# A change to a kernel

A Trainium2 kernel in Tile. Each change is traced through the code before it is run; then its result is given, and at the end why.

## The inputs

From the reference program:

~~~python
D_MODEL = 1024
BATCH = 1
SEQ = 1024
DEPTH = 1
D_MIX = D_MODEL
HEAD_DIM = 64
D_ATTN = D_MIX // 2
D_CONV = D_MIX - D_ATTN
N_HEADS = D_ATTN // HEAD_DIM
N_KV_HEADS = 2
GQA_GROUP = N_HEADS // N_KV_HEADS
D_KV = N_KV_HEADS * HEAD_DIM
WINDOW = 128
BLOCK = WINDOW
CONV_WIDTH = 31
N_BUCKETS = 32
MAX_DISTANCE = 128
D_FF = 2816
FFN_CONV_WIDTH = 3
LN_EPS = 1e-5
DEEPNORM_ALPHA = (2.0 * DEPTH) ** 0.25
DEEPNORM_BETA = (8.0 * DEPTH) ** -0.25
Q_END = D_ATTN
K_END = Q_END + D_KV
V_END = K_END + D_KV
A_END = V_END + D_CONV
D_IN = A_END + D_CONV
kernel_name = "hybrid_swa_sink_conformer_convffn_deepnorm"
_first_inputs = setup_inputs
_narrow_inputs = setup_inputs
~~~

The reference program's inputs, by name, type and shape:

~~~text
x: float32 [1, 1024, 1024]
w_in: float32 [1, 1024, 1792]
b_in: float32 [1, 1792]
attn_sinks: float32 [1, 8]
rel_bias_table: float32 [32, 8]
conv_dw_w: float32 [1, 31, 512]
conv_dw_b: float32 [1, 512]
conv_ln_g: float32 [1, 512]
conv_ln_b: float32 [1, 512]
attn_out_gain: float32 [1, 512]
conv_out_gain: float32 [1, 512]
w_out: float32 [1, 1024, 1024]
b_out: float32 [1, 1024]
ln1_g: float32 [1, 1024]
ln1_b: float32 [1, 1024]
w_up: float32 [1, 1024, 5632]
ffn_dw_w: float32 [1, 3, 5632]
ffn_dw_b: float32 [1, 5632]
w_down: float32 [1, 2816, 1024]
ln2_g: float32 [1, 1024]
ln2_b: float32 [1, 1024]
~~~

## The kernel

This version passes the check below. Parts that the changes do not touch are left out, as marked.

~~~python
from contextlib import ExitStack
import math
import numpy as np
import concourse.bass as bass
import concourse.tile as tile
from concourse import mybir
from concourse._compat import with_exitstack
F32 = mybir.dt.float32
F32R = mybir.dt.float32r
AF = mybir.ActivationFunctionType
ALU = mybir.AluOpType
P = 128
S = 1024
D = 1024
KT = D // P
NH = 8
HD = 64
DA = 512
W = 128
NB = S // W
HALF = 512
TB = HALF // P
KW = 31
DFF = 2816
NC = DFF // P
NBUCKET = 32
EPS = 1e-5
ALPHA = 2.0 ** 0.25
NEG = -1e30
LINE = 384
GROUP = 2
ALONE = 6
SCRIPT = ('0hx00j0hxixxiiiacaaaaaaaaaaaaannnaaagaggqqgaaaqkqoAAAoAAAAAo'
          'ACAoAAllAANAAAANAlAlfNfAOOOfOffLLLLsffffsss')
SKEW = (1, 2, 5)
KOFF = (4, 5)
AHEAD = 1
LNM = (0, 0, 1, 1)
XM = (1, 1)
PT = {'x0': 'AT', 'x1': 'AS', 'glu0': 'AS', 'glu1': 'A', 'kv0': 'A', 'kv1': 'A', 'q0': 'A', 'q1': 'A', 'v0': 'T', 'v1': 'T',
      'joint': 'ATSACSYC',
      'tail': 'T', 'out0': 'A', 'out1': 'A', 'ln0': 'A', 'ln1': 'A', 'up0': 'AY', 'up1': 'AY', 'down0': 'SCY', 'down1': 'S'}
PS = {'A': 2, 'S': 2, 'T': 1, 'Y': 1, 'C': 2}
UNIT = 512
BASE = 384
D0 = 74
LANES = {
    'raw': [D0, D0 + 2, D0 + 4], 'wh': [D0 + i for i in range(6, 12)], 'wl': [D0 + i for i in range(12, 17)],
    'z': [D0 + i for i in (17, 18, 19)], 'cy': [D0 + i for i in range(20, 28)], 'p': [D0 + i for i in range(28, 32)],
    'hank': [D0 + i for i in range(28, 32)], 'bias': [D0 + i for i in range(32, 36)], 'sq': [D0 + 36],
    'nsum': [8, 9], 'nz': [10], 'nsq': [48, 49, 50, 51], 'ph': [52, 54],
    'bo': [D0 + 20], 'g1': [D0 + 22], 'b1': [D0 + 20],
    'oh': [16, 17, 18, 19, 20, 21], 'ol': [22, 23, 24, 25, 26, 27], 'or': [28, 30],
    'gh': [40, 41, 42, 43], 'gl': [44, 45, 46, 47],
}
LANES_NORM1 = {'nsum': [68, 69], 'nz': [70], 'nsq': [64, 65, 66, 67]}
LANES_OUT1 = {'bo': [32], 'oh': [48, 49, 50, 51, 52], 'ol': [53, 54, 55, 38, 39], 'or': [34, 36]}
LANES_FFN = {'gh': [D0 + i for i in range(28, 32)], 'gl': [D0 + i for i in range(24, 28)]}
LANES_JOINT = {'z': [D0 + i for i in (17, 18, 19, 36)],
               'ts': [D0 + i for i in (32, 33, 34)], 'u': [D0 + i for i in (20, 21, 22, 23)],
               'wl': [D0 + i for i in (12, 13, 14, 15, 16, 35)]}
FREE = [i for a in (0, 1, 2, 3, 5) for i in range(8 * a, 8 * a + 8)]
LANES_END = {'g2': [D0 + 32], 'b2': [D0 + 34], 'wl': [D0 + i for i in range(12, 17)], 'gh': FREE[0:6], 'gl': FREE[6:12], 'dh': FREE[12:24], 'dl': FREE[24:36]}
@with_exitstack
def hybrid_layer_kernel(
    ctx: ExitStack,
    tc: tile.TileContext,
    x, w_in, b_in, attn_sinks, rel_bias_table, conv_dw_w, conv_dw_b,
    conv_ln_g, conv_ln_b, attn_out_gain, conv_out_gain, w_out, b_out,
    ln1_g, ln1_b, w_up, ffn_dw_w, ffn_dw_b, w_down, ln2_g, ln2_b,
    c_mats, c_line, out,
):
    nc = tc.nc
    ps = ctx.enter_context(tc.tile_pool(name="ps", bufs=4, space=bass.MemoryType.PSUM))
    dr = ctx.enter_context(tc.tile_pool(name="dr", bufs=1, space=bass.MemoryType.DRAM))
    lanes = {k: list(v) for k, v in LANES.items()}
    turn = {}
    placed = {}
    def at(byte, shape, dt=F32, tag="t"):
        key = (byte, tuple(shape), dt)
        if key not in placed:
            placed[key] = nc.alloc_sbuf_tensor_at(f"{tag}_{len(placed)}", list(shape), dt, offset=BASE + byte)[:]
        return placed[key]
    def sbt(shape, tag, dt=F32):
        lane = lanes[tag]
        k = turn.get(tag, 0) % len(lane)
        turn[tag] = k + 1
        return at(lane[k] * 4 * UNIT, shape, dt, tag)
    def psA(shape=(P, 512)):
        return ps.tile(list(shape), F32, name="psA", tag="A", bufs=PS["A"])
    def psB(shape=(P, 512), tag="T"):
        return ps.tile(list(shape), F32, name="ps" + tag, tag=tag, bufs=PS[tag])
    ps_turn = {}
    def psk(key, shape=(P, 512)):
        tags = PT[key]
        k = ps_turn[key] = ps_turn.get(key, -1) + 1
        return psB(shape, tags[k % len(tags)])
    def f(ap):
        return ap.bitcast(F32)
# ... lines 100 to 102 left out
    def chain(first, last):
        if last_bulk[0] is not None:
            tc.add_manual_dep(first.ins, last_bulk[0].ins.name, order, reason="matrix products keep their order")
        last_bulk[0] = last
    last_tap = [None]
    def tap(i):
        if last_tap[0] is not None:
            tc.add_manual_dep(i.ins, last_tap[0].ins.name, order, reason="one convolution tap at a time")
        last_tap[0] = i
    def load(dst, src):
        i = nc.sync.dma_start(out=dst, in_=src).ins
        if last_load[0] is not None:
            tc.add_manual_dep(i, last_load[0].name, order, reason="loads keep their order")
        last_load[0] = i
    tiny = at(111 * 4 * UNIT, [P, 408], F32, "tiny")
    rings, top = {}, [0]
    def ring(tag, w, n):
        if tag not in rings:
            rings[tag] = [top[0], 0, n]
            top[0] += w * n
        r = rings[tag]
        o = r[0] + r[1] % r[2] * w
        r[1] += 1
        return tiny[:, o:o + w]
    HC = 4 * (KW - 1 + HALF)
    def hconv_area(H):
        return at((56 + 8 * H) * 4 * UNIT, [P, 4, KW - 1 + HALF], F32, "hconv")
    def early(o, n, parts=P):
        return at(56 * 4 * UNIT + 4 * (HC + o), [P, n], F32, "early")[0:parts, :]
# ... lines 132 to 148 left out
    def r128(ap):
        return ap.rearrange("(r c) -> r c", c=P)
# ... lines 151 to 155 left out
    nc.vector.memset(pr3, 0.0)
    def head_rows(dst, src):
        for g in range(2):
            nc.scalar.dma_start(
                out=dst[:, g * HD:(g + 1) * HD],
                in_=src[g * 256:(g + 1) * 256].rearrange("(i d) -> i d", d=HD))
# ... lines 162 to 172 left out
    def parameters():
        tp = psB()
        for i, pr in enumerate((pr1, pr2, pr3)):
            nc.tensor.transpose(out=tp[:, i * P:(i + 1) * P], in_=pr, identity=ident)
        nc.vector.tensor_copy(out=par, in_=tp[:, 0:3 * P].rearrange("p (i c) -> p i c", c=P))
        nc.vector.tensor_scalar(out=bq8, in0=par[:, 0, 0:4], scalar1=-0.125, scalar2=None, op0=ALU.mult)
    def pcol(t, i):
        return par[:, t, i:i + 1]
    bk, bv = pcol(0, 4), pcol(0, 5)
    ba = [pcol(0, 6 + i) for i in range(4)]
    bg = [pcol(0, 10 + i) for i in range(4)]
    cdb = [pcol(0, 14 + i) for i in range(4)]
    clg = [pcol(0, 18 + i) for i in range(4)]
    clb = [pcol(0, 22 + i) for i in range(4)]
    gain = [pcol(0, 26 + i) for i in range(8)]
    fdb = [pcol(0, 34 + i) for i in range(2 * NC)]
    fw = [[pcol(2, i) for i in range(2 * NC)], [pcol(2, 44 + i) for i in range(2 * NC)],
          [pcol(0, 78 + i) for i in range(2 * NC)]]
    def cdw(k, c):
        return pcol(1, k * 4 + c)
    def split_part(part, tags=("wh", "wl")):
        n, m = part.shape[1], part.shape[2]
        h = sbt([P, n, m], tags[0], F32R)
        nc.scalar.copy(out=h, in_=part)
        l = sbt([P, n, m], tags[1], F32R)
        nc.gpsimd.tensor_tensor(out=l, in0=part, in1=f(h), op=ALU.subtract)
        return [h[:, j, :] for j in range(n)], [l[:, j, :] for j in range(n)]
    def split_weights(src_dma, shape=(P, KT, P), tags=("wh", "wl", "raw")):
        raw = sbt(list(shape), tags[2])
        for dst, src in src_dma(raw):
            load(dst, src)
        n = shape[1]
        hs, ls = [], []
        for k in range(2):
            h, l = split_part(raw[:, k * n // 2:(k + 1) * n // 2, :], tags)
            hs += h
            ls += l
        return hs, ls
    def cols(w, c0):
        wv = w.rearrange("(kt p) m -> p kt m", p=P)
        return lambda raw: [(raw, wv[:, :, c0:c0 + P])]
    def qcols(i):
        def g(raw):
            r = []
            for k in range(2):
                c0 = k * 256 + i * HD
                r.append((raw[:, :, k * HD:(k + 1) * HD],
                          w_in.rearrange("(kt p) m -> p kt m", p=P)[:, :, c0:c0 + HD]))
            return r
        return g
    def mm3(o, wh, wl, xh, xl):
        m = []
        for kt in range(KT):
            m.append(nc.tensor.matmul(out=o, lhsT=wh[kt], rhs=xh[kt], start=kt == 0, stop=False))
            m.append(nc.tensor.matmul(out=o, lhsT=wh[kt], rhs=xl[kt], start=False, stop=False))
        for kt in range(KT):
            m.append(nc.tensor.matmul(out=o, lhsT=wl[kt], rhs=xh[kt], start=False, stop=kt == KT - 1))
        chain(m[0], m[-1])
    def transpose_split(src, xh, xl, t, key):
        for q in range(2):
            b = psk(key)
            for k in range(4):
                kt = q * 4 + k
                nc.tensor.transpose(out=b[:, k * P:(k + 1) * P], in_=src[:, kt * P:(kt + 1) * P], identity=ident)
            bv_ = b.rearrange("p (k t) -> p k t", t=P)
            hd = xh[q][:, :, t * P:(t + 1) * P]
            nc.scalar.copy(out=hd, in_=bv_)
            nc.vector.tensor_tensor(out=xl[q][:, :, t * P:(t + 1) * P], in0=bv_, in1=f(hd), op=ALU.subtract)
    def bcast_row(v, tag):
        t = sbt([P, D], tag)
        load(t, v.partition_broadcast(P))
        return t
    def rsqrt_eps(out_, in_, n, tag="rv"):
        v = ring(tag, 4, 4)
        nc.vector.tensor_scalar(out=v[:, 0:n], in0=in_, scalar1=EPS, scalar2=None, op0=ALU.add)
        nc.gpsimd.tensor_tensor(out=out_, in0=v[:, 0:n], in1=mhalf[:, 0:n], op=ALU.pow)
    def row_stats(r):
        st = ring("st", 12, 2).rearrange("p (a b) -> p a b", a=2)
        for i in range(2):
            nc.vector.bn_stats(out=st[:, i, :], in_=r[:, i * 512:(i + 1) * 512])
        mv = ring("mv", 2, 2)
        nc.vector.bn_aggr(out=mv, in_=st.rearrange("p a b -> p (a b)"))
        rstd = ring("rstd", 1, 2)
        rsqrt_eps(rstd, mv[:, 1:2], 1)
        return mv, rstd
    def layer_norm_rows(r, g, b, H):
        mv, rstd = row_stats(r)
        if LNM[H]:
            nc.vector.scalar_tensor_tensor(out=r, in0=r, scalar=mv[:, 0:1], in1=g, op0=ALU.subtract, op1=ALU.mult)
            nc.vector.scalar_tensor_tensor(out=r, in0=r, scalar=rstd, in1=b, op0=ALU.mult, op1=ALU.add)
        else:
            nc.vector.tensor_scalar(out=r, in0=r, scalar1=mv[:, 0:1], scalar2=rstd, op0=ALU.subtract, op1=ALU.mult)
            nc.gpsimd.tensor_tensor(out=r, in0=r, in1=g, op=ALU.mult)
            nc.vector.tensor_tensor(out=r, in0=r, in1=b, op=ALU.add)
    xT = {}
# ... lines 268 to 270 left out
    yA, yC, sA, sC = {}, {}, {}, {}
    x1T = {}
    acc = {}
    def area(i):
        return at(i * 4 * 4 * UNIT, [P, 4, HALF], F32R, "x")
    def pair(i):
        return area(2 * i), area(2 * i + 1)
    kt_ = at(36 * 4 * UNIT, [P, 2, S], F32R, "kh")
    kh, kl = kt_[:, 0, :], kt_[:, 1, :]
    def load_x(H):
        (h0, l0), (h1, l1) = pair(2 * H), pair(2 * H + 1)
        xT[H] = ((h0, h1), (l0, l1))
        for t in range(TB):
            xr = sbt([P, D], "raw")
            r0 = (H * TB + t) * P
            load(xr, x[r0:r0 + P, :])
            transpose_split(xr, (h0, h1), (l0, l1), t, "x%d" % H)
            yield
    def glu(H, c):
        xh, xl = [[x_[kt // 4][:, kt % 4, :] for kt in range(KT)] for x_ in xT[H]]
        wa = split_weights(cols(w_in, 768 + c * P))
        pa = psk("glu%d" % H)
        mm3(pa, *wa, xh, xl)
        wg = split_weights(cols(w_in, 1280 + c * P))
        pg = psk("glu%d" % H)
        mm3(pg, *wg, xh, xl)
        sg = sbt([P, HALF], "z")
# ... lines 298 to 305 left out
    def proj_kv(H):
        xh, xl = [[x_[kt // 4][:, kt % 4, :] for kt in range(KT)] for x_ in xT[H]]
        w = split_weights(cols(w_in, 512))
        p = psk("kv%d" % H)
        mm3(p, *w, xh, xl)
        kf = sbt([P, HALF], "z")
        nc.scalar.activation(out=kf, in_=p, func=AF.Identity, bias=bk, scale=1.0)
        sl = slice(H * HALF, (H + 1) * HALF)
        nc.scalar.copy(out=kh[:, sl], in_=kf)
        nc.gpsimd.tensor_tensor(out=kl[:, sl], in0=kf, in1=f(kh[:, sl]), op=ALU.subtract)
        w = split_weights(cols(w_in, 640))
        p = psk("kv%d" % H)
        mm3(p, *w, xh, xl)
        vf = sbt([P, HALF], "z")
        nc.scalar.activation(out=vf, in_=p, func=AF.Identity, bias=bv, scale=1.0)
        b = psk("v%d" % H)
        for t in range(TB):
            nc.tensor.transpose(out=b[:, t * P:(t + 1) * P], in_=vf[:, t * P:(t + 1) * P], identity=ident)
        vp_ = []
        for t in range(TB):
            v = at(((32 if H == 0 else 48) + t) * 4 * UNIT, [P, 2, 2, P], F32R, "vpad")
            nc.gpsimd.memset(f(v), 0.0)
            for g in range(2):
                cs = slice(g * HD, (g + 1) * HD)
                src = b[:, t * P + g * HD:t * P + (g + 1) * HD]
                nc.scalar.copy(out=v[:, 0, g, cs], in_=src)
                nc.vector.tensor_tensor(out=v[:, 1, g, cs], in0=src, in1=f(v[:, 0, g, cs]), op=ALU.subtract)
            vp_.append(v)
        vp[H] = vp_
    def proj_q(H):
        xh, xl = [[x_[kt // 4][:, kt % 4, :] for kt in range(KT)] for x_ in xT[H]]
        qh, ql = pair(5 if H == 0 else 0)
        qT[H] = (qh, ql)
        for i in range(4):
            w = split_weights(qcols(i))
            p = psk("q%d" % H)
            mm3(p, *w, xh, xl)
            qf = sbt([P, HALF], "z")
            nc.scalar.activation(out=qf, in_=p, func=AF.Identity, bias=bq8[:, i:i + 1], scale=-0.125)
            nc.scalar.copy(out=qh[:, i, :], in_=qf)
            nc.gpsimd.tensor_tensor(out=ql[:, i, :], in0=qf, in1=f(qh[:, i, :]), op=ALU.subtract)
            yield
    def conv_pair(H, c0, dst):
        KO = KOFF[H]
        extra = {}
        for i, c in enumerate((c0, c0 + 1)):
            for k in range(KO):
                slot = 2 * i if k == 0 else 1
                prod = at(64 * 4 * UNIT + 4 * (HC + slot * HALF), [P, HALF], F32, "cp")
                nc.scalar.mul(out=prod, in_=hconv[H, c][:, k:k + HALF], mul=cdw(k, c))
                if k == 0:
                    extra[c] = prod
                else:
                    nc.gpsimd.tensor_tensor(out=extra[c], in0=extra[c], in1=prod, op=ALU.add)
        chains = {c: psB(tag="C") for c in (c0, c0 + 1)}
        for k in range(KW - 1, KO - 1, -1):
            for c in (c0, c0 + 1):
                src = hconv[H, c][:, k:k + HALF]
                if k == KW - 1:
                    tap(nc.vector.tensor_scalar(out=chains[c], in0=src, scalar1=cdw(k, c), scalar2=cdb[c],
                                                op0=ALU.mult, op1=ALU.add))
                else:
                    to = dst[c] if k == KO else chains[c]
                    tap(nc.vector.scalar_tensor_tensor(out=to, in0=src, scalar=cdw(k, c), in1=chains[c],
                                                       op0=ALU.mult, op1=ALU.add))
            if k % 8 == 0:
                yield
        for c in (c0, c0 + 1):
            nc.gpsimd.tensor_tensor(out=dst[c], in0=dst[c], in1=extra[c], op=ALU.add)
    def conv(H):
        y = [sbt([P, HALF], "cy") for c in range(4)]
        for c0 in (0, 2):
            yield from conv_pair(H, c0, y)
        cyt[H] = y
    def conv_norm(H):
        y = cyt[H]
        mean = psB(tag="C")
        sums = [sbt([P, HALF], "nsum") for _ in range(2)]
        for i in range(2):
            nc.gpsimd.tensor_tensor(out=sums[i], in0=y[2 * i], in1=y[2 * i + 1], op=ALU.add)
        nc.gpsimd.tensor_tensor(out=sums[0], in0=sums[0], in1=sums[1], op=ALU.add)
        nc.tensor.matmul(out=mean, lhsT=ones, rhs=sums[0], start=True, stop=True)
        var = psB((P, 4), "C")
        sqs = []
        for c in range(4):
            nc.vector.tensor_tensor(out=y[c], in0=y[c], in1=mean, op=ALU.subtract)
            sq = sbt([P, HALF], "nsq")
            nc.scalar.square(out=sq, in_=y[c])
            sqs.append(sq)
        yield
        for t in range(TB):
            for c in range(4):
                nc.tensor.matmul(out=var[:, t:t + 1], lhsT=sqs[c][:, t * P:(t + 1) * P], rhs=ones[:, 0:1],
                                 start=c == 0, stop=c == 3)
        rstd = ring("crstd", 4, 2)
        rsqrt_eps(rstd, var, 4, "nrv")
        dg = sbt([P, TB, P], "nz")
        for t in range(TB):
            nc.vector.tensor_scalar(out=dg[:, t, :], in0=ident, scalar1=rstd[:, t:t + 1], scalar2=None, op0=ALU.mult)
        rb = psB(tag="C")
        nc.tensor.matmul(out=rb, lhsT=ones1, rhs=dg, start=True, stop=True)
        yield
        yh, yl = [[a[:, c, :] for c in range(4)] for a in pair(1)]
        sqs = []
        for c in range(4):
            nc.vector.tensor_tensor(out=y[c], in0=y[c], in1=rb, op=ALU.mult)
            nc.scalar.activation(out=y[c], in_=y[c], func=AF.Silu, bias=clb[c], scale=clg[c])
            nc.scalar.mul(out=yh[c], in_=y[c], mul=gain[4 + c])
            nc.vector.scalar_tensor_tensor(out=yl[c], in0=y[c], scalar=gain[4 + c], in1=f(yh[c]),
                                           op0=ALU.mult, op1=ALU.subtract)
            sq = sbt([P, HALF], "nsq")
            nc.scalar.square(out=sq, in_=y[c])
            sqs.append(sq)
        ms = psB((P, 4), "C")
        for t in range(TB):
            for c in range(4):
                nc.tensor.matmul(out=ms[:, t:t + 1], lhsT=sqs[c][:, t * P:(t + 1) * P], rhs=ones[:, 0:1],
                                 start=c == 0, stop=c == 3)
        s = ring("sC", 4, 2)
        rsqrt_eps(s, ms, 4, "nrv")
        yC[H] = (yh, yl)
        sC[H] = s
        yield
    def attn(H):
        bias = bias_t[0]
        s = ring("sA", 4, 2)
        sA[H] = s
        yp, pts, phs, sqs, sms = {}, {}, {}, {}, {}
        units = [(t, g, pr) for t in range(TB) for g in range(2) for pr in range(2)]
        def front(u):
            t, g, pr = u
            b = H * TB + t
# ... lines 438 to 440 left out
            ks = slice(k0, k0 + 2 * P)
            lo = P if b == 0 else 0
            nk = 2 * P - lo
            sc = psB((P, 2, 2 * W), "S")
            pt = sbt([P, 2, 2 * W], "p")
            if pr == 0:
                sms[t, g] = ring("sm", 12, 4)
            m, es, den = [sms[t, g][:, 4 * k:4 * k + 4] for k in range(3)]
            for i in range(2):
                for n, (a, c) in enumerate(((qh, kh), (qh, kl), (ql, kh))):
                    nc.tensor.matmul(out=sc[:, i, :], lhsT=a[gs, 2 * pr + i, :], rhs=c[gs, ks],
                                     start=n == 0, stop=n == 2)
            h0 = g * 4 + pr * 2
            for i in range(2):
                h, j = h0 + i, 2 * pr + i
                nc.vector.tensor_tensor_reduce(
                    out=pt[:, i, lo:], in0=sc[:, i, 0:nk], in1=bias[h0 // 2][:, i, lo:], op0=ALU.add, op1=ALU.min,
                    scale=1.0, scalar=nsink[:, h:h + 1], accum_out=m[:, j:j + 1])
            for i in range(2):
                h, j = h0 + i, 2 * pr + i
                nc.scalar.activation(out=pt[:, i, lo:], in_=pt[:, i, lo:], func=AF.Exp, bias=m[:, j:j + 1],
                                     scale=-1.0, accum_out=den[:, j:j + 1])
# ... lines 463 to 485 left out
        def back(u):
# ... lines 487 to 502 left out
            if (g, pr) == (1, 1):
# ... lines 504 to 513 left out
                yA[b] = (yh, yl)
        def tail(t):
            ms = psk("tail", (P, 4))
            for i in range(4):
                nc.tensor.matmul(out=ms[:, 0:1], lhsT=sqs[t][:, i * P:(i + 1) * P], rhs=ones[:, 0:1],
                                 start=i == 0, stop=i == 3)
            rsqrt_eps(s[:, t:t + 1], ms[:, 0:1], 1)
        n = len(units)
        m0, b0, t0 = SKEW
        for k in range(n + t0):
# ... lines 524 to 531 left out
            yield
    def wout_rows(c0, q0):
        def g(raw):
            r = []
            for j in range(4):
                c = c0 + j
                if c < 4:
                    for k in range(2):
                        rows = slice(k * 256 + c * HD, k * 256 + (c + 1) * HD)
                        r.append((raw[k * HD:(k + 1) * HD, j, :], w_out[rows, q0:q0 + 256]))
            if c0 >= 4:
                r = [(raw, w_out[c0 * P:(c0 + 4) * P, q0:q0 + 256].rearrange("(c p) n -> p c n", p=P))]
            return r
        return g
    def split_wout(c0, q0):
        return split_weights(wout_rows(c0, q0), (P, 4, 256), ("oh", "ol", "or"))
    cyt = {}
    bias_t = {}
    def out_proj(H):
        ych, ycl = yC[H]
        bo = bcast_row(b_out, "bo")
        for t in range(TB):
            b = H * TB + t
            a = at((56 + 2 * b) * 4 * UNIT, [P, D], F32, "acc")
            acc[b] = a
            load(a, x[b * P:(b + 1) * P, :])
            if XM[H]:
                nc.vector.scalar_tensor_tensor(out=a, in0=a, scalar=ALPHA, in1=bo, op0=ALU.mult, op1=ALU.add)
            else:
                nc.scalar.mul(out=a, in_=a, mul=ALPHA)
                nc.gpsimd.tensor_tensor(out=a, in0=a, in1=bo, op=ALU.add)
        for q in range(4):
            wa = split_wout(0, q * 256)
            wc = split_wout(4, q * 256)
            for t in range(TB):
                b = H * TB + t
                cs = slice(q * 256, (q + 1) * 256)
                yah, yal = yA[b]
                ts_ = slice(t * P, (t + 1) * P)
                pa = psk("out%d" % H, (P, 2, 256))
                m = []
                for c in range(4):
                    m.append(nc.tensor.matmul(out=pa[:, 0, :], lhsT=yah[:, c, :], rhs=wa[0][c], start=c == 0, stop=False))
                    m.append(nc.tensor.matmul(out=pa[:, 0, :], lhsT=yah[:, c, :], rhs=wa[1][c], start=False, stop=False))
                    m.append(nc.tensor.matmul(out=pa[:, 0, :], lhsT=yal[:, c, :], rhs=wa[0][c], start=False, stop=c == 3))
                for c in range(4):
                    m.append(nc.tensor.matmul(out=pa[:, 1, :], lhsT=ych[c][:, ts_], rhs=wc[0][c], start=c == 0, stop=False))
                    m.append(nc.tensor.matmul(out=pa[:, 1, :], lhsT=ych[c][:, ts_], rhs=wc[1][c], start=False, stop=False))
                    m.append(nc.tensor.matmul(out=pa[:, 1, :], lhsT=ycl[c][:, ts_], rhs=wc[0][c], start=False, stop=c == 3))
                if H == 0:
                    chain(m[0], m[-1])
                a = acc[b][:, cs]
                nc.vector.scalar_tensor_tensor(out=a, in0=pa[:, 0, :], scalar=sA[H][:, t:t + 1], in1=a,
                                               op0=ALU.mult, op1=ALU.add)
                nc.vector.scalar_tensor_tensor(out=a, in0=pa[:, 1, :], scalar=sC[H][:, t:t + 1], in1=a,
                                               op0=ALU.mult, op1=ALU.add)
            yield
    def ln1(H, g, b):
        (h0, l0), (h1, l1) = [pair(i) for i in ((2, 3) if H == 0 else (4, 6))]
        xh, xl = (h0, h1), (l0, l1)
        x1T[H] = (xh, xl)
        for t in range(TB):
            a = acc[H * TB + t]
            layer_norm_rows(a, g, b, H)
            transpose_split(a, xh, xl, t, "ln%d" % H)
            nc.scalar.mul(out=a, in_=a, mul=ALPHA)
            yield
    def up_branch(H, u):
        xh, xl = [[x_[kt // 4][:, kt % 4, :] for kt in range(KT)] for x_ in x1T[H]]
        w = split_weights(cols(w_up, u * P))
        p = psk("up%d" % H)
        mm3(p, *w, xh, xl)
        z = sbt([P, HALF], "z")
        nc.scalar.activation(out=z, in_=p, func=AF.Identity, bias=fdb[u], scale=fw[2][u])
        if H == 0:
            nc.vector.tensor_copy(out=carry[:, u, :], in_=p[:, HALF - 2:HALF])
        nc.vector.scalar_tensor_tensor(out=z[:, 1:], in0=p[:, 0:HALF - 1], scalar=fw[1][u], in1=z[:, 1:],
                                       op0=ALU.mult, op1=ALU.add)
        nc.vector.scalar_tensor_tensor(out=z[:, 2:], in0=p[:, 0:HALF - 2], scalar=fw[0][u], in1=z[:, 2:],
                                       op0=ALU.mult, op1=ALU.add)
        if H == 1:
            nc.vector.scalar_tensor_tensor(out=z[:, 0:1], in0=carry[:, u, 1:2], scalar=fw[1][u], in1=z[:, 0:1],
                                           op0=ALU.mult, op1=ALU.add)
            nc.vector.scalar_tensor_tensor(out=z[:, 0:2], in0=carry[:, u, :], scalar=fw[0][u], in1=z[:, 0:2],
                                           op0=ALU.mult, op1=ALU.add)
        return z
    def up(H, c):
        zg = up_branch(H, c)
        nc.scalar.activation(out=zg, in_=zg, func=AF.Silu)
        zu = up_branch(H, NC + c)
        nc.vector.tensor_tensor(out=zu, in0=zu, in1=zg, op=ALU.mult)
        gh, gl = sbt([P, HALF], "gh", F32R), sbt([P, HALF], "gl", F32R)
        nc.scalar.copy(out=gh, in_=zu)
        nc.vector.tensor_tensor(out=gl, in0=zu, in1=f(gh), op=ALU.subtract)
        return gh, gl
    def wdown(c, tags=("wh", "wl", "raw")):
        return split_weights(lambda raw: [(raw.rearrange("p k m -> p (k m)"), w_down[c * P:(c + 1) * P, :])],
                             (P, 2, HALF), tags)
    def down(H, gs, ws, after=None, key=None, together=1):
        units = [(t, ch) for t in range(TB) for ch in range(2)]
        n = len(gs)
        for u0 in range(0, len(units), together):
            block = units[u0:u0 + together]
            p = [psk(key or "down%d" % H) for _ in block]
            m = []
            for j in range(n):
                gh, gl = gs[j]
                for o, (t, ch) in zip(p, block):
                    tsl = slice(t * P, (t + 1) * P)
                    wh, wl = [w[ch] for w in ws[j]]
                    m.append(nc.tensor.matmul(out=o, lhsT=gh[:, tsl], rhs=wh, start=j == 0, stop=False))
                    m.append(nc.tensor.matmul(out=o, lhsT=gh[:, tsl], rhs=wl, start=False, stop=False))
                    m.append(nc.tensor.matmul(out=o, lhsT=gl[:, tsl], rhs=wh, start=False, stop=j == n - 1))
            if key is not None:
                chain(m[0], m[-1])
            for o, (t, ch) in zip(p, block):
                asl = acc[H * TB + t][:, ch * 512:(ch + 1) * 512]
                nc.vector.tensor_tensor(out=asl, in0=o, in1=asl, op=ALU.add)
                if after is not None and ch == 1:
                    after(t)
    def ffn(H, cs):
        for c0 in range(0, len(cs), GROUP):
            group = cs[c0:c0 + GROUP]
            gs = []
            for c in group:
                gs.append(up(H, c))
                yield
            ws = [wdown(c) for c in group]
            down(H, gs, ws)
            yield
    left = {}
    turns = [0]
    sums = {n: [[a[:, k, :] for k in range(4)] for a in pair(i)] for n, i in ((1, 5), (3, 0), (2, 1), (4, 2))}
    def add(o, *terms):
        (x0, s0), (x1, s1) = terms[0], terms[1]
        nc.vector.tensor_tensor(out=o, in0=x0, in1=x1, op=ALU.add if s1 > 0 else ALU.subtract)
        for x_, s_ in terms[2:]:
            nc.vector.tensor_tensor(out=o, in0=o, in1=x_, op=ALU.add if s_ > 0 else ALU.subtract)
    def keep(n, k, o):
        h, l = [x_[k] for x_ in sums[n]]
        nc.scalar.copy(out=h, in_=o)
        nc.gpsimd.tensor_tensor(out=l, in0=o, in1=f(h), op=ALU.subtract)
    def left_sums():
        a1h, a1l = x1T[1]
        a2h, a2l = x1T[0]
        o = {}
        for k in range(4):
            p1h, p1l, p2h, p2l = [[f(a[i][:, k, :]) for i in range(2)] for a in (a1h, a1l, a2h, a2l)]
            for n in (1, 3, 2):
                o[n] = sbt([P, HALF], "u")
                if n == 1:
                    add(o[n], (p2h[0], 1), (p2h[1], 1), (p2l[0], 1), (p2l[1], 1))
                elif n == 3:
                    add(o[n], (p1h[0], 1), (p2h[0], -1), (p1l[0], 1), (p2l[0], -1))
                else:
                    add(o[n], (o[1], 1), (p1h[0], -1), (p1l[0], -1))
                keep(n, k, o[n])
            yield
    def last_sum():
        a1h, a1l = x1T[1]
        a2h, a2l = x1T[0]
        for k in range(4):
            o = sbt([P, HALF], "u")
            s2h, s2l = [f(x_[k]) for x_ in sums[2]]
            add(o, (f(a1h[1][:, k, :]), 1), (s2h, -1), (f(a1l[1][:, k, :]), 1), (s2l, -1))
            keep(4, k, o)
        def ks(a):
            return [a[:, k, :] for k in range(4)]
        left.update({1: (ks(a1h[0]), ks(a1l[0])), 2: (ks(a1h[1]), ks(a1l[1])), 3: sums[4], 4: (ks(a2h[1]), ks(a2l[1])),
                     5: sums[1], 6: sums[2], 7: sums[3]})
    def product(o, n, w):
        wh, wl = w
        xh, xl = left[n]
        m = []
        for k in range(4):
            m.append(nc.tensor.matmul(out=o, lhsT=wh[k], rhs=xh[k], start=k == 0, stop=False))
            m.append(nc.tensor.matmul(out=o, lhsT=wh[k], rhs=xl[k], start=False, stop=False))
        for k in range(4):
            m.append(nc.tensor.matmul(out=o, lhsT=wl[k], rhs=xh[k], start=False, stop=k == 3))
        chain(m[0], m[-1])
    def conv3(src, u, before):
        z = sbt([P, HALF], "z")
        nc.scalar.activation(out=z, in_=src, func=AF.Identity, bias=fdb[u], scale=fw[2][u])
        nc.vector.scalar_tensor_tensor(out=z[:, 1:], in0=src[:, 0:HALF - 1], scalar=fw[1][u], in1=z[:, 1:],
                                       op0=ALU.mult, op1=ALU.add)
        nc.vector.scalar_tensor_tensor(out=z[:, 2:], in0=src[:, 0:HALF - 2], scalar=fw[0][u], in1=z[:, 2:],
                                       op0=ALU.mult, op1=ALU.add)
        if before is not None:
# ... lines 720 to 724 left out
    def gated(zg, zu, o):
        nc.scalar.activation(out=o, in_=zg, func=AF.Silu)
        nc.vector.tensor_tensor(out=o, in0=zu, in1=o, op=ALU.mult)
        gh, gl = sbt([P, HALF], "gh", F32R), sbt([P, HALF], "gl", F32R)
        nc.scalar.copy(out=gh, in_=o)
        nc.vector.tensor_tensor(out=gl, in0=o, in1=f(gh), op=ALU.subtract)
        return gh, gl
    def joint_up(c):
        raws = []
        for u in (c, NC + c):
            raw = sbt([P, KT, P], "raw")
            for dst, src in cols(w_up, u * P)(raw):
                load(dst, src)
            raws.append(raw)
        (b11, b21), (b12, b22) = [(r[:, 0:4, :], r[:, 4:8, :]) for r in raws]
        def tsum(x0, x1):
            t = sbt([P, 4, P], "ts")
            nc.gpsimd.tensor_tensor(out=t, in0=x0, in1=x1, op=ALU.subtract)
            return t
        def prod(n, b):
            o = psk("joint")
            product(o, n, split_part(b))
            return o
        def usum(o, x0, x1):
            nc.vector.tensor_tensor(out=o, in0=x0, in1=x1, op=ALU.add)
        c11, c12, c21 = [sbt([P, HALF], "u") for _ in range(3)]
        p1 = prod(1, b11)
        nc.scalar.copy(out=c11, in_=p1)
# ... lines 753 to 768 left out
        nc.scalar.copy(out=last, in_=p5[:, HALF - 2:])
# ... lines 770 to 778 left out
    def halo(z, before, u):
        nc.vector.scalar_tensor_tensor(out=z[:, 0:1], in0=before[:, HALF - 1:], scalar=fw[1][u], in1=z[:, 0:1],
                                       op0=ALU.mult, op1=ALU.add)
        nc.vector.scalar_tensor_tensor(out=z[:, 0:2], in0=before[:, HALF - 2:], scalar=fw[0][u], in1=z[:, 0:2],
                                       op0=ALU.mult, op1=ALU.add)
    def joint(cs, between):
        for c0 in range(0, len(cs), GROUP):
            group = cs[c0:c0 + GROUP]
            gs = [joint_up(c) for c in group]
            if c0 + GROUP >= len(cs):
                between()
            ws = [wdown(c) for c in group]
            for H in range(2):
                down(H, [g[H] for g in gs], ws, None, "joint", 4)
    def finish(H, t, g, b):
        a = acc[H * TB + t]
        layer_norm_rows(a, g, b, 2 + H)
        r0 = (H * TB + t) * P
        nc.scalar.dma_start(out=out[r0:r0 + P, :], in_=a)
# ... lines 798 to 803 left out
        c0, c1 = slice(0, 512), slice(512, D)
# ... lines 805 to 813 left out
    def ffn_last(H, gs, cs, g, b):
        gs = gs + [up(H, c) for c in cs[len(gs):]]
        ws = [wdown(c, ("dh", "dl", "raw")) for c in cs]
        def after(t):
            (finish if t < TB - 1 else finish_last)(H, t, g, b)
        down(H, gs, ws, after)
    def drain(*gens):
        gens = list(gens)
        while gens:
            for g in list(gens):
                try:
                    next(g)
                except StopIteration:
                    gens.remove(g)
    def rel_line():
# ... lines 829 to 839 left out
        dline = dr.tile([NH, LINE], F32, name="dline")
# ... lines 841 to 843 left out
        for h2 in range(NH // 2):
            hank.append(sbt([P, 2, 2 * W], "hank"))
            nc.scalar.dma_start(
                out=hank[h2],
                in_=bass.AP(tensor=dl.tensor, offset=dl.offset + 2 * h2 * LINE, ap=[[1, P], [LINE, 2], [1, 2 * W]]))
        return hank
    def rel_spread(hank):
        bias = []
        for h2 in range(NH // 2):
            bp = psB()
            nc.tensor.matmul(out=bp, lhsT=flip, rhs=hank[h2], start=True, stop=True)
            bias.append(sbt([P, 2, 2 * W], "bias"))
            nc.scalar.copy(out=bias[h2].rearrange("p h k -> p (h k)"), in_=bp)
        return bias
    def glus(H):
        for c in range(4):
            glu(H, c)
            yield
    alone, both = list(range(ALONE)), list(range(ALONE, NC))
    def once(step):
        step()
        yield
    def line_bias():
        hank = rel_line()
        yield
        bias_t[0] = rel_spread(hank)
        yield
    norm1 = []
    def first_norm():
        norm1.extend((bcast_row(ln1_g, 'g1'), bcast_row(ln1_b, 'b1')))
        yield from ln1(0, *norm1)
    def second_conv_norm():
        lanes.update(LANES_NORM1)
        yield from conv_norm(1)
    def second_out():
        lanes.update(LANES_OUT1)
        for i, _ in enumerate(out_proj(1)):
            if i == 1:
                lanes.update(LANES_FFN)
            yield
    def second_norm():
        lanes.update(LANES_JOINT)
        yield from ln1(1, *norm1)
    steps = {'0': glus(0), 'h': line_bias(), 'j': once(lambda: proj_kv(0)), 'i': proj_q(0), 'x': load_x(1),
             'c': conv(0), 'a': attn(0), 'n': conv_norm(0), 'g': glus(1), 'k': once(lambda: proj_kv(1)),
             'q': proj_q(1), 'A': attn(1), 'o': out_proj(0), 'l': first_norm(), 'C': conv(1),
             'N': second_conv_norm(), 'f': ffn(0, alone), 'O': second_out(), 'L': second_norm(),
             's': left_sums()}
    drain(load_x(0))
    parameters()
    for k in SCRIPT:
        if k in 'cC':
            drain(steps[k])
        else:
            next(steps[k], None)
    drain(*steps.values())
    last_sum()
    first = []
    def between():
        lanes.update(LANES_END)
        first.extend(up(1, c) for c in alone[:AHEAD])
    joint(both, between)
    g2, b2 = bcast_row(ln2_g, 'g2'), bcast_row(ln2_b, 'b2')
    for t in range(TB):
        finish(0, t, g2, b2)
    ffn_last(1, first, alone, g2, b2)
_INS = ['x', 'w_in', 'b_in', 'attn_sinks', 'rel_bias_table', 'conv_dw_w', 'conv_dw_b', 'conv_ln_g', 'conv_ln_b',
        'attn_out_gain', 'conv_out_gain', 'w_out', 'b_out', 'ln1_g', 'ln1_b', 'w_up', 'ffn_dw_w', 'ffn_dw_b',
        'w_down', 'ln2_g', 'ln2_b']
def _constants():
    mats = np.stack([np.eye(P, dtype=np.float32), np.fliplr(np.eye(P, dtype=np.float32))])
    line = np.zeros((NBUCKET + 1, LINE), np.float32)
    for s in range(LINE):
        d = 2 * W - 1 - s
        if 0 <= d < W:
            half = NBUCKET // 2
            b = d if d < half else min(half + int(math.log(d / half) / math.log(W / half) * (NBUCKET - half)), NBUCKET - 1)
            line[b, s] = 1.0
        else:
            line[NBUCKET, s] = NEG
    return mats, line
def kernel(**inputs):
# ... lines 926 to 931 left out
    for name in _INS + ['c_mats', 'c_line']:
        if name == 'c_mats':
            a = mats
        elif name == 'c_line':
            a = line
        else:
            a = np.ascontiguousarray(given[name])
            if name != 'rel_bias_table':
                a = a.reshape(a.shape[1:])
        arrays[f"in_{name}"] = a
        args.append(nc.dram_tensor(f"in_{name}", a.shape, mybir.dt.from_np(a.dtype), kind="ExternalInput").ap())
    args.append(nc.dram_tensor("out_0", (S, D), F32, kind="ExternalOutput").ap())
    nc.alloc_sbuf_tensor("held", [P, (BASE - 384) // 4 + 111 * UNIT + 408], F32)
# ... lines 945 to 949 left out
~~~

## The check

Each version is built for the chip and then run in the instruction-level simulator with its race detector on. The run must end, and the outputs must be finite and agree with the reference within bounds. A version can fail by a data race, a semaphore race, a deadlock, NaN or inf, wrong values, a read of memory that it has not written, or a refusal by the build. The simulator fills memory that was never written with NaN and refuses most reads of bytes that still belong to an earlier tile. Tile gives a tile its slot at its first write; tiles of one tag take their slots in the order in which the code first writes them, while other ready work may be reordered; a deadlock over slots is found when the kernel is built.

## Change 1, to the kernel above

~~~diff
--- before.py
+++ after.py
@@ -31,7 +31,7 @@
 GROUP = 2
 ALONE = 6
 SCRIPT = ('0hx00j0hxixxiiiacaaaaaaaaaaaaannnaaagaggqqgaaaqkqoAAAoAAAAAo'
-          'ACAoAAllAANAAAANAlAlfNfAOOOfOffLLLLsffffsss')
+          'ACAoAAllAANAAAANAlAlfNfAOOOfsOsssffLLLLffff')
 SKEW = (1, 2, 5)
 KOFF = (4, 5)
 AHEAD = 1
@@ -39,7 +39,7 @@
 XM = (1, 1)
 PT = {'x0': 'AT', 'x1': 'AS', 'glu0': 'AS', 'glu1': 'A', 'kv0': 'A', 'kv1': 'A', 'q0': 'A', 'q1': 'A', 'v0': 'T', 'v1': 'T',
       'joint': 'ATSACSYC',
-      'tail': 'T', 'out0': 'A', 'out1': 'A', 'ln0': 'A', 'ln1': 'A', 'up0': 'AY', 'up1': 'AY', 'down0': 'SCY', 'down1': 'S'}
+      'tail': 'T', 'out0': 'A', 'out1': 'A', 'ln0': 'A', 'ln1': 'TC', 'sum1': 'T', 'up0': 'AY', 'up1': 'AY', 'down0': 'SCY', 'down1': 'S'}
 PS = {'A': 2, 'S': 2, 'T': 1, 'Y': 1, 'C': 2}
 UNIT = 512
 BASE = 384
@@ -57,8 +57,7 @@
 LANES_OUT1 = {'bo': [32], 'oh': [48, 49, 50, 51, 52], 'ol': [53, 54, 55, 38, 39], 'or': [34, 36]}
 LANES_FFN = {'gh': [D0 + i for i in range(28, 32)], 'gl': [D0 + i for i in range(24, 28)]}
 LANES_JOINT = {'z': [D0 + i for i in (17, 18, 19, 36)],
-               'ts': [D0 + i for i in (32, 33, 34)], 'u': [D0 + i for i in (20, 21, 22, 23)],
-               'wl': [D0 + i for i in (12, 13, 14, 15, 16, 35)]}
+               'ts': [D0 + i for i in (32, 33, 34)], 'u': [D0 + i for i in (20, 21, 22, 23)]}
 FREE = [i for a in (0, 1, 2, 3, 5) for i in range(8 * a, 8 * a + 8)]
 LANES_END = {'g2': [D0 + 32], 'b2': [D0 + 34], 'wl': [D0 + i for i in range(12, 17)], 'gh': FREE[0:6], 'gl': FREE[6:12], 'dh': FREE[12:24], 'dl': FREE[24:36]}
 @with_exitstack
@@ -229,8 +228,10 @@
             m.append(nc.tensor.matmul(out=o, lhsT=wl[kt], rhs=xh[kt], start=False, stop=kt == KT - 1))
         chain(m[0], m[-1])
     def transpose_split(src, xh, xl, t, key):
+        banks = []
         for q in range(2):
             b = psk(key)
+            banks.append(b)
             for k in range(4):
                 kt = q * 4 + k
                 nc.tensor.transpose(out=b[:, k * P:(k + 1) * P], in_=src[:, kt * P:(kt + 1) * P], identity=ident)
@@ -238,6 +239,7 @@
             hd = xh[q][:, :, t * P:(t + 1) * P]
             nc.scalar.copy(out=hd, in_=bv_)
             nc.vector.tensor_tensor(out=xl[q][:, :, t * P:(t + 1) * P], in0=bv_, in1=f(hd), op=ALU.subtract)
+        return banks
     def bcast_row(v, tag):
         t = sbt([P, D], tag)
         load(t, v.partition_broadcast(P))
@@ -593,8 +595,10 @@
         for t in range(TB):
             a = acc[H * TB + t]
             layer_norm_rows(a, g, b, H)
-            transpose_split(a, xh, xl, t, "ln%d" % H)
+            banks = transpose_split(a, xh, xl, t, "ln%d" % H)
             nc.scalar.mul(out=a, in_=a, mul=ALPHA)
+            if H == 1:
+                other_sums(t, *[b.rearrange("p (k t) -> p k t", t=P) for b in banks])
             yield
     def up_branch(H, u):
         xh, xl = [[x_[kt // 4][:, kt % 4, :] for kt in range(KT)] for x_ in x1T[H]]
@@ -661,40 +665,42 @@
             yield
     left = {}
     turns = [0]
-    sums = {n: [[a[:, k, :] for k in range(4)] for a in pair(i)] for n, i in ((1, 5), (3, 0), (2, 1), (4, 2))}
-    def add(o, *terms):
-        (x0, s0), (x1, s1) = terms[0], terms[1]
-        nc.vector.tensor_tensor(out=o, in0=x0, in1=x1, op=ALU.add if s1 > 0 else ALU.subtract)
-        for x_, s_ in terms[2:]:
-            nc.vector.tensor_tensor(out=o, in0=o, in1=x_, op=ALU.add if s_ > 0 else ALU.subtract)
-    def keep(n, k, o):
-        h, l = [x_[k] for x_ in sums[n]]
+    area_of = {1: 5, 3: 0, 2: 1, 4: 2}
+    sums = {n: [[a[:, k, :] for k in range(4)] for a in pair(i)] for n, i in area_of.items()}
+    last_f = at((D0 + 32) * 4 * UNIT, [P, 4, HALF], F32, "lastf")
+    def part(x_, t):
+        return x_[:, :, t * P:(t + 1) * P]
+    def into(o, x0, x1, op):
+        nc.vector.tensor_tensor(out=o, in0=x0, in1=x1, op=op)
+    def split_to(h, l, o):
         nc.scalar.copy(out=h, in_=o)
-        nc.gpsimd.tensor_tensor(out=l, in0=o, in1=f(h), op=ALU.subtract)
-    def left_sums():
-        a1h, a1l = x1T[1]
-        a2h, a2l = x1T[0]
-        o = {}
+        into(l, o, f(h), ALU.subtract)
+    def first_sums():
+        (h0, h1), (l0, l1) = x1T[0]
         for k in range(4):
-            p1h, p1l, p2h, p2l = [[f(a[i][:, k, :]) for i in range(2)] for a in (a1h, a1l, a2h, a2l)]
-            for n in (1, 3, 2):
-                o[n] = sbt([P, HALF], "u")
-                if n == 1:
-                    add(o[n], (p2h[0], 1), (p2h[1], 1), (p2l[0], 1), (p2l[1], 1))
-                elif n == 3:
-                    add(o[n], (p1h[0], 1), (p2h[0], -1), (p1l[0], 1), (p2l[0], -1))
-                else:
-                    add(o[n], (o[1], 1), (p1h[0], -1), (p1l[0], -1))
-                keep(n, k, o[n])
+            o = psk("sum1")
+            into(o, f(h0[:, k, :]), f(h1[:, k, :]), ALU.add)
+            into(o, o, f(l0[:, k, :]), ALU.add)
+            into(o, o, f(l1[:, k, :]), ALU.add)
+            split_to(*[x_[k] for x_ in sums[1]], o)
             yield
+    def other_sums(t, b0, b1):
+        (h0, h1), (l0, l1) = [[f(part(a, t)) for a in x_] for x_ in x1T[0]]
+        into(b0, b0, h0, ALU.subtract)
+        into(b0, b0, l0, ALU.subtract)
+        split_to(*[part(a, t) for a in pair(area_of[3])], b0)
+        into(b0, h1, b0, ALU.subtract)
+        into(b0, b0, l1, ALU.add)
+        s2h, s2l = [part(a, t) for a in pair(area_of[2])]
+        split_to(s2h, s2l, b0)
+        into(b1, b1, f(s2h), ALU.subtract)
+        into(part(last_f, t), b1, f(s2l), ALU.subtract)
     def last_sum():
         a1h, a1l = x1T[1]
         a2h, a2l = x1T[0]
         for k in range(4):
-            o = sbt([P, HALF], "u")
-            s2h, s2l = [f(x_[k]) for x_ in sums[2]]
-            add(o, (f(a1h[1][:, k, :]), 1), (s2h, -1), (f(a1l[1][:, k, :]), 1), (s2l, -1))
-            keep(4, k, o)
+            split_to(*[x_[k] for x_ in sums[4]], last_f[:, k, :])
+        lanes['wl'] = [D0 + i for i in (12, 13, 14, 15, 16, 35)]
         def ks(a):
             return [a[:, k, :] for k in range(4)]
         left.update({1: (ks(a1h[0]), ks(a1l[0])), 2: (ks(a1h[1]), ks(a1l[1])), 3: sums[4], 4: (ks(a2h[1]), ks(a2l[1])),
@@ -888,7 +894,7 @@
              'c': conv(0), 'a': attn(0), 'n': conv_norm(0), 'g': glus(1), 'k': once(lambda: proj_kv(1)),
              'q': proj_q(1), 'A': attn(1), 'o': out_proj(0), 'l': first_norm(), 'C': conv(1),
              'N': second_conv_norm(), 'f': ffn(0, alone), 'O': second_out(), 'L': second_norm(),
-             's': left_sums()}
+             's': first_sums()}
     drain(load_x(0))
     parameters()
     for k in SCRIPT:
~~~

### Trace

1. The diff, hunk by hunk.
 - SCRIPT: the four `s` steps move before `LLLL`.
 - PT: `ln1` goes from `A` to `TC`; new key `sum1` on `T`.
 - LANES_JOINT: loses its six-lane `wl`.
 - `transpose_split`: returns its two PSUM tiles.
 - `ln1`: for H == 1 calls `other_sums` with those tiles.
 - Sums: `add`, `keep` and `left_sums` go; `first_sums`, `other_sums`, `split_to`, `into`, `part` and `last_f` (SBUF units 106 to 109) come. `last_sum` only splits `last_f`, then sets six `wl` lanes.
 - Steps: `'s'` maps to `first_sums()`.

2. Step counts. The tail is `...lAlfNfAOOOfsOsssffLLLLffff`. `A` occurs 8 times in the first string and 13 in the second, 21 in all, equal to `n + t0` = 16 + 5. `O` occurs four times, matching q = 0..3, and the fourth comes before `L`. `l` occurs four times, all before the first `s`. `f` occurs 9 times: three groups of two, each two `up` steps and one `down` step. No generator starts before its data has been emitted.

3. Is `x1T[0]` complete when `first_sums` reads it? `first_norm` runs `ln1(0)`, which fills `pair(2)`, `pair(3)` (units 16 to 31) over t = 0..3, one per `l`. The first `s` comes later. `(h0, h1), (l0, l1) = x1T[0]` matches `x1T[H] = (xh, xl)`.

4. Does `sums[1]` overwrite something live? `pair(5)` is areas 10 and 11, units 40 to 47. `qT[0]` was there, then `yA` of the first half, but `attn(0)` and `out_proj(0)` are over. The early lanes `'gh': [40, 41, 42, 43]` and `'gl': [44..47]` hold the first two `up` results. The third `f`, just before the first `s`, is the `down` that reads them. The second `O` (i == 1) has already installed LANES_FFN, so later `gh`/`gl` sit at 102 to 105 and 98 to 101. The `s` writes follow all those reads in code order and Tile orders the WAR pair. Out-projection lanes are 32 to 39 and 48 to 55, also disjoint. Moving `s` one `f` earlier would have broken this; here it holds.

5. `sums[3]` is `pair(0)`, units 0 to 7, holding `qT[1]` and then the `yA` that `attn(1)` leaves in its place; `out_proj(1)` reads it until the fourth `O`, before `L`. `sums[2]` is `pair(1)`, units 8 to 15, holding `yC[1]`; `out_proj(1)` reads it until the fourth `O`, before `L`. The new first write at t = 0 of `L` is after both.

6. `last_f`: 4 × 512 floats from unit 106 cover 106 to 109.
 - `bias` is there, last read by `attn(1)`.
 - `ts` (106 to 108) is used only in `joint_up`, after `last_sum`.
 - The old `wl` lane `D0 + 35` = 109 would have clobbered slice k = 3 in the `ffff` steps after `L`; the diff removes it from LANES_JOINT and restores it after the split calls of `last_sum`.
 - `g2` and `b2` load after `joint`.
 - `z` at 110 and `tiny` at 111 stay outside.

7. With five `wl` lanes during the last `f` steps, is a live weight lost? A `wdown` group keeps 2 chunks × 2 parts = 4 tiles, within five. An `up` keeps two. At the switch to six no emitted-later reader of an old tile exists, and the counter then walks consecutive lanes, so four stay distinct. The removed `u` calls number 12 + 4 = 16, a multiple of four, so the `u` phase is unchanged.

8. PSUM slots. Tags total 2+2+1+1+2 = 8 banks. In `L` at t = 0, `psk("ln1")` gives `T` for q = 0 and `C` for q = 1; t = 1..3 repeat, since two calls advance by two. `T` has one buffer: `b0(1)` waits for the last access of `b0(0)`, the `split_to` for `sums[2]`. That needs `x1T[0]`, ACT and DVE, behind PE work that is traced before it. Can `b1` block `b0`? `b1(t)` is last read after `s2h`, `s2l`, which come from `b0(t)`, first written before `b1(t)`. `C` has two buffers; `down0` takes its `C` tile for the next group after all four. No `T` tile is requested between obtaining `b0` and finishing it. No cycle. The four `sum1` tiles also finish one at a time.

9. Operand legality. `into(o, f(h0..), f(h1..))`: two SBUF inputs, both from partition 0, fp32 PSUM output. Every later `into` has at most one PSUM input: `o,l0`; `o,l1`; `b0,h0`; `b0,l0`; `h1,b0`; `b0,l1`; `b1,s2h`; `b1,s2l`; and `o,f(h)` in `split_to`. The subtraction in `split_to` is on `nc.vector`; the removed `keep` used GPSIMD, which could not read PSUM, and no GPSIMD instruction now touches these banks. Outputs `h` and `l` stay F32R, so the products' operand types are the same. Shapes: `b0` viewed `[128, 4, 128]`, `part(a, t)` `[128, 4, 128]`. Writes are 4-byte, as the Trainium skill's PSUM page requires.

10. In-place change of `b0` and its neighbours. `transpose_split` emits ACT copy `hd` and DVE `xl` reads first; the DVE `b0 -= h0` follows, a WAR against ACT in the same bank, and Tile serializes same-bank accesses within a tensor. The same holds for `split_to(..., b0)` before `into(b0, h1, b0)`. The next owner of the bank writes by transpose or a matmul with `start`, so DVE-written data is not accumulated onto. `nc.scalar.mul(out=a...)` alters SBUF `a` only; `b0`/`b1` already hold the unscaled transposes.

11. Values. Write A for the second half of the sequence and B for the first. `b0` = A0 − B0h − B0l = A0 − B0: old sum 3. Then B1h − b0 + B1l = B0 + B1 − A0: old sum 2. `last_f` = A1 − s2h − s2l: old sum 4 before its split. Sum 1 = B0 + B1 with both low parts. Signs agree in all four; only rounding order differs. At t = 0 columns 0 to 127 are written, at t = 3 columns 384 to 511, so `last_f` is full before `last_sum`.

12. `sums[4]` in `pair(2)` (units 16 to 23) overwrites B0; its readers, `up(0)` and both sum routines, are emitted before, after `drain`. `left[4]` uses `pair(3)`, untouched. The names `add` and `keep` have no printed use left; `joint_up` is partly left out and defines its own `usum` and `tsum`, so nothing is concluded there.

13. Weighing: no printed line gives a fault. The riskiest new access is the early write of `sums[1]` over units 40 to 47 while `ffn(0)` has pending `gh`/`gl`; the third `f` before the first `s`, with LANES_FFN installed at the second `O`, closes it. Next is `last_f` against `wl` lane 109, closed by setting that lane inside `last_sum`. The forecast is a pass.

Verdict before the run: it passes the check (chance of passing: 88 in 100).

### Result

The version passed the check. It also gave the right result on a Trainium2 chip.

## Why change 1 passed

A near version read memory that it had not written, or went out of bounds:

~~~text
RuntimeError: Attempt to read data for sbuf tensor x_7_88 (id: 14) accessed memory that's potentially conflicting with
  - gh_107_3419 (line 81, id: 114)
~~~

From that version to this one (the hunks that bear on the fault; 6 others are left out):

~~~diff
--- before.py
+++ after.py
@@ -32,5 +32,5 @@
 ALONE = 6
 SCRIPT = ('0hx00j0hxixxiiiacaaaaaaaaaaaaannnaaagaggqqgaaaqkqoAAAoAAAAAo'
-          'ACAoAAllAANAAAANAlAlfNfAOOOfOffLLLLffff')
+          'ACAoAAllAANAAAANAlAlfNfAOOOfsOsssffLLLLffff')
 SKEW = (1, 2, 5)
 KOFF = (4, 5)
@@ -596,5 +598,6 @@
             banks = transpose_split(a, xh, xl, t, "ln%d" % H)
             nc.scalar.mul(out=a, in_=a, mul=ALPHA)
-            (first_sums if H == 0 else other_sums)(t, *[b.rearrange("p (k t) -> p k t", t=P) for b in banks])
+            if H == 1:
+                other_sums(t, *[b.rearrange("p (k t) -> p k t", t=P) for b in banks])
             yield
     def up_branch(H, u):
@@ -663,39 +666,39 @@
     left = {}
     turns = [0]
-    sums = {n: [[a[:, k, :] for k in range(4)] for a in pair(i)] for n, i in ((1, 5), (3, 0), (2, 1), (4, 2))}
     area_of = {1: 5, 3: 0, 2: 1, 4: 2}
+    sums = {n: [[a[:, k, :] for k in range(4)] for a in pair(i)] for n, i in area_of.items()}
+    last_f = at((D0 + 32) * 4 * UNIT, [P, 4, HALF], F32, "lastf")
     def part(x_, t):
         return x_[:, :, t * P:(t + 1) * P]
-    def keep(n, t, o):
-        h, l = [part(a, t) for a in pair(area_of[n])]
-        nc.scalar.copy(out=h, in_=o)
-        nc.vector.tensor_tensor(out=l, in0=o, in1=f(h), op=ALU.subtract)
     def into(o, x0, x1, op):
         nc.vector.tensor_tensor(out=o, in0=x0, in1=x1, op=op)
-    def first_sums(t, b0, b1):
-        xh, xl = x1T[0]
-        into(b1, b1, f(part(xh[0], t)), ALU.add)
-        into(b1, b1, f(part(xl[0], t)), ALU.add)
-        keep(1, t, b1)
-    last_f = at((D0 + 32) * 4 * UNIT, [P, 4, HALF], F32, "lastf")
+    def split_to(h, l, o):
+        nc.scalar.copy(out=h, in_=o)
+        into(l, o, f(h), ALU.subtract)
+    def first_sums():
+        (h0, h1), (l0, l1) = x1T[0]
+        for k in range(4):
+            o = psk("sum1")
+            into(o, f(h0[:, k, :]), f(h1[:, k, :]), ALU.add)
+            into(o, o, f(l0[:, k, :]), ALU.add)
+            into(o, o, f(l1[:, k, :]), ALU.add)
+            split_to(*[x_[k] for x_ in sums[1]], o)
+            yield
     def other_sums(t, b0, b1):
-        xh, xl = x1T[0]
-        into(b0, b0, f(part(xh[0], t)), ALU.subtract)
-        into(b0, b0, f(part(xl[0], t)), ALU.subtract)
-        keep(3, t, b0)
-        into(b0, f(part(xh[1], t)), b0, ALU.subtract)
-        into(b0, b0, f(part(xl[1], t)), ALU.add)
-        keep(2, t, b0)
-        s2h, s2l = [f(part(a, t)) for a in pair(area_of[2])]
-        into(b1, b1, s2h, ALU.subtract)
-        into(part(last_f, t), b1, s2l, ALU.subtract)
+        (h0, h1), (l0, l1) = [[f(part(a, t)) for a in x_] for x_ in x1T[0]]
+        into(b0, b0, h0, ALU.subtract)
+        into(b0, b0, l0, ALU.subtract)
+        split_to(*[part(a, t) for a in pair(area_of[3])], b0)
+        into(b0, h1, b0, ALU.subtract)
+        into(b0, b0, l1, ALU.add)
+        s2h, s2l = [part(a, t) for a in pair(area_of[2])]
+        split_to(s2h, s2l, b0)
+        into(b1, b1, f(s2h), ALU.subtract)
+        into(part(last_f, t), b1, f(s2l), ALU.subtract)
     def last_sum():
         a1h, a1l = x1T[1]
         a2h, a2l = x1T[0]
         for k in range(4):
-            h, l = [x_[k] for x_ in sums[4]]
-            o = last_f[:, k, :]
-            nc.scalar.copy(out=h, in_=o)
-            nc.vector.tensor_tensor(out=l, in0=o, in1=f(h), op=ALU.subtract)
+            split_to(*[x_[k] for x_ in sums[4]], last_f[:, k, :])
         lanes['wl'] = [D0 + i for i in (12, 13, 14, 15, 16, 35)]
         def ks(a):
@@ -892,5 +895,5 @@
              'q': proj_q(1), 'A': attn(1), 'o': out_proj(0), 'l': first_norm(), 'C': conv(1),
              'N': second_conv_norm(), 'f': ffn(0, alone), 'O': second_out(), 'L': second_norm(),
-             }
+             's': first_sums()}
     drain(load_x(0))
     parameters()
~~~

The easiest break was the early write of `sums[1]`. `area_of` puts it in `pair(5)`, units 40 to 47, and the original lanes `'gh': [40, 41, 42, 43]` and `'gl': [44, 45, 46, 47]` cover the same bytes.

The near version called `first_sums` from `ln1` for H == 0, on the `l` steps. All four `l` come before the first `f`. The first two `f` then ran `up` with the original lanes and wrote `gh` and `gl` over finished sums. The message says a read of `x_7_88` met bytes of `gh_107_3419`. The reader is likely a `joint` product using `left[5]`, since `5: sums[1]`; the message does not name it.

Here `'s': first_sums()` is its own generator, and the script has `OOOfsOsssff`. The second `O` installs `LANES_FFN`, moving later `gh` and `gl` to units 102 to 105 and 98 to 101. The third `f` is the `down` that consumes the two old pairs. Only then does the first `s` write units 40 to 47, and no later printed lane returns there before `joint` has read the sums.

The deciding rule, from the message and the stated check, is that most reads fail when their bytes now belong to another tensor. The code supplies the overlap and the order.

The trace in hindsight. The forecast was right. Step 4 decided it: units 40 to 47, the third `f` as the `down` of the first group, and `LANES_FFN` installed at the second `O`. Recounted: 8 + 13 = 21 `A`, nine `f`, four `l`, 12 + 4 = 16 removed `u` calls, `last_f` in units 106 to 109, and 8 PSUM banks all agree.

The last reads of `qT` and `bias` in steps 5 and 6 lie partly in left-out lines of `attn`, and steps 7 and 12 touch `joint_up`, also partly left out. The passed check settles the slot question of step 8, which the build decides, and the values of step 11, which the simulator run decides; the separate chip run gave the right result.

To carry over. When a sum or other long-lived value is computed earlier into a fixed SBUF area, list every lane table that covers those units, and check that its last old tile is consumed before the new write and that no new tile is taken from those lanes until the value's last read, using the emission order in the script.
